# A change to a kernel

A Trainium2 kernel in Tile. Each change is traced through the code before it is run; then its result is given, and at the end why.

## The inputs

From the reference program:

~~~python
D_MODEL = 2048
BATCH = 1
SEQ = 256
DEPTH = 4
DEC_BATCH = 8
DEC_SEQ = 8
PAST_LEN = 2048
PAGE_SIZE = 128
N_MIXERS = 3
RMS_EPS = 1e-6
A_HEADS = 32
A_KV_HEADS = 4
A_HEAD_DIM = 64
A_GROUP = A_HEADS // A_KV_HEADS
A_Q_DIM = A_HEADS * A_HEAD_DIM
A_KV_DIM = A_KV_HEADS * A_HEAD_DIM
A_IN_DIM = 2 * A_Q_DIM + 2 * A_KV_DIM
WINDOW = 128
ATTN_BLOCK = 128
ROT_DIM = A_HEAD_DIM // 4
ROPE_THETA = 500000.0
CONV_WIDTH = 3
B_WIDTH = D_MODEL
B_IN_DIM = 4 * B_WIDTH
C_HEADS = 16
C_KEY_DIM = 128
C_VAL_DIM = D_MODEL // C_HEADS
C_F_DIM = C_HEADS * C_KEY_DIM
C_I_DIM = C_HEADS * C_VAL_DIM
C_IN_DIM = 2 * C_F_DIM + C_I_DIM + D_MODEL
C_CHUNK = 32
N_A_LAYERS = (DEPTH + 2) // 3
N_B_LAYERS = (DEPTH + 1) // 3
N_C_LAYERS = DEPTH // 3
kernel_name = "hybrid_swa_conv_hgrn2_step"
_drawn_inputs = setup_inputs
def setup_inputs(seed: int = 0) -> dict:
    key = jax.random.key(seed)
    ks = jax.random.split(key, 20)
    nrm = lambda k, shape, scale: jax.random.normal(k, shape, jnp.float32) * scale
    win_rows = min(WINDOW, PAST_LEN)
    return {
        "x_prompt": nrm(ks[0], (BATCH, SEQ, D_MODEL), 1.0),
        "x_sample": nrm(ks[1], (DEC_BATCH, DEC_SEQ, D_MODEL), 1.0),
        "cache_k": nrm(ks[2], (N_A_LAYERS, DEC_BATCH, win_rows, A_KV_HEADS, A_HEAD_DIM), 1.0),
        "cache_v": nrm(ks[3], (N_A_LAYERS, DEC_BATCH, win_rows, A_KV_HEADS, A_HEAD_DIM), 1.0),
        "state_conv": nrm(ks[4], (N_B_LAYERS, DEC_BATCH, CONV_WIDTH - 1, B_WIDTH), 1.0),
        "state_hgrn": nrm(ks[5], (N_C_LAYERS, DEC_BATCH, C_HEADS, C_KEY_DIM, C_VAL_DIM), 0.4),
        "ln_g": 1.0 + nrm(ks[6], (DEPTH, D_MODEL), 0.02),
        "final_g": 1.0 + nrm(ks[7], (D_MODEL,), 0.02),
        "a_w_in": nrm(ks[8], (N_A_LAYERS, D_MODEL, A_IN_DIM), D_MODEL ** -0.5),
        "a_w_out": nrm(ks[9], (N_A_LAYERS, A_Q_DIM, D_MODEL), A_Q_DIM ** -0.5),
        "a_sinks": nrm(ks[10], (N_A_LAYERS, A_HEADS), 0.5),
        "b_w_in": nrm(ks[11], (N_B_LAYERS, D_MODEL, B_IN_DIM), D_MODEL ** -0.5),
        "b_conv_w": nrm(ks[12], (N_B_LAYERS, CONV_WIDTH, B_WIDTH), CONV_WIDTH ** -0.5),
        "b_w_out": nrm(ks[13], (N_B_LAYERS, B_WIDTH, D_MODEL), B_WIDTH ** -0.5),
        "c_w_in": nrm(ks[14], (N_C_LAYERS, D_MODEL, C_IN_DIM), D_MODEL ** -0.5),
        "c_norm_g": 1.0 + nrm(ks[15], (N_C_LAYERS, C_VAL_DIM), 0.02),
        "c_w_out": nrm(ks[16], (N_C_LAYERS, C_I_DIM, D_MODEL), C_I_DIM ** -0.5),
        "c_lb_logits": nrm(ks[17], (DEPTH, C_F_DIM), 0.1),
    }
def setup_inputs(seed=0):
    import zlib
    import numpy as np
    out = dict(_drawn_inputs(seed))
    spreads = {}
    factors = {'final_g': 2.827, 'a_sinks': 5.093, 'c_norm_g': 6.044}
    for name, (base, spread) in spreads.items():
        noise = np.random.default_rng([zlib.crc32(name.encode()), seed]).standard_normal(out[name].shape)
        drawn = base * np.exp(spread * noise) if base else spread * noise
        out[name] = __import__('jax').numpy.asarray(drawn.astype(out[name].dtype))
    for name, factor in factors.items():
        out[name] = (out[name] * factor).astype(out[name].dtype)
    return out
~~~

## The kernel

This version passes the check below. Parts that the changes do not touch are left out, as marked.

~~~python
from collections import deque
from contextlib import ExitStack
import numpy as np
import concourse.bass as bass
from concourse import mybir
F = mybir.dt.float32
R = mybir.dt.float32r
I32 = mybir.dt.int32
ACTF = mybir.ActivationFunctionType
ALU = mybir.AluOpType
AX = mybir.AxisListType
D = 2048
NM = 16
TP = 256
NB = 8
TS = 8
NTOK = TP + NB * TS
KINDS = ["A", "B", "C", "A"]
EPS = 1e-6
BIG = 1.0e30
PV_LN, PV_FIN, PV_CONV, PV_LB, PV_NG = 0, 64, 80, 128, 192
PV_SINK, PV_SSINK, PV_W = 193, 257, 261
LA_MASK, LA_SMASK, LA_C, LA_S, LA_PM, LA_W, LA_KV, LA_BD = 0, 384, 648, 968, 1288, 1292, 1292, 1548
LC_CM, LC_CMS, LC_SC, LC_BM, LC_BU, LC_ATS, LC_W, LC_AT, LC_ATZ, LC_END = 0, 128, 192, 512, 516, 524, 652, 652, 1164, 1420
LW = 1932
class Pool:
    def __init__(self, pool, tag, cap, words):
        self.pool, self.tag, self.cap, self.words, self.used, self.n = pool, tag, cap, words, 0, 0
    def ok(self, n=1):
        return self.used + n <= self.cap
    def get(self, shape, dtype=F):
        assert self.ok(), self.tag
        size = 1
        for s in shape[1:]:
            size *= s
        assert size <= self.words, (self.tag, shape)
        self.used += 1
        self.n += 1
        flat = self.pool.tile([128, self.words], dtype, tag=self.tag, name=f"{self.tag}_{self.n}")
        ap = flat[0:shape[0], 0:size]
        if len(shape) > 2:
            names = "abcde"[: len(shape) - 1]
            ap = ap.rearrange(
                f"p ({' '.join(names)}) -> p {' '.join(names)}", **{n: s for n, s in zip(names, shape[1:])}
            )
        return ap
    def free(self, n=1):
        self.used -= n
        assert self.used >= 0
class Lanes:
    def __init__(self, names):
        self.q = {n: deque() for n in names}
        self.cur = {n: None for n in names}
        self.at = {n: 0 for n in names}
        self.now = 0
    def add(self, lane, gen):
        self.q[lane].append(gen)
    def pump(self):
        self.now += 1
        assert self.now < 100000, "the lanes wait for each other"
        for n in self.q:
            while self.at[n] <= self.now:
                if self.cur[n] is None:
                    if not self.q[n]:
                        break
                    self.cur[n] = self.q[n].popleft()
                try:
                    d = next(self.cur[n])
                    self.at[n] = self.now + d
                except StopIteration:
                    self.cur[n] = None
    def idle(self):
        return all(c is None for c in self.cur.values()) and not any(self.q.values())
RESERVE = 8
NORM_A = ((0, 0),)
Y = {"spt": 9, "spv": 7, "qk": 5, "pt": 9, "pv": 6, "nrm": 16}
def trunk_kernel(ctx, tc, ins, outs):
    nc = tc.nc
    M, V, A, G, SP = nc.tensor, nc.vector, nc.scalar, nc.gpsimd, nc.sync
    class T:
        @staticmethod
        def matmul(**kw):
            return tc.keep_in_program_order(M.matmul(**kw))
        @staticmethod
        def transpose(**kw):
            return tc.keep_in_program_order(M.transpose(**kw))
    def pool(name, bufs, **kw):
        return ctx.enter_context(tc.tile_pool(name=name, bufs=bufs, **kw))
# ... lines 89 to 91 left out
    sm = Pool(pool("sm", 4, space=bass.MemoryType.PSUM), "sm", 4, 512)
# ... lines 93 to 102 left out
    L = Lanes(["evac", "att0", "att1", "smp", "gpr", "s0l", "gla", "nrm", "zy"])
    ident = const.tile([128, 128], F, name="ident")
    ones = const.tile([128, 128], F, name="ones")
    pv = const.tile([128, PV_W], F, name="pv")
    lbA = const.tile([128, NM], F, name="lbA")
    lbB = const.tile([128, NM], F, name="lbB")
    nghalf = const.tile([128, 1], F, name="nghalf")
    rb = const.tile([128, NTOK], F, name="rb")
    nsink = const.tile([128, PV_W - PV_SINK], F, name="nsink")
    acc = const.tile([128, NTOK], F, name="acc")
    qzs = const.tile([128, 2, 128], F, name="qzs")
    scv = const.tile([128, NM, 2 * NB], F, name="scv")
    xs_dram = [dram.tile([128, NM, NTOK], F, name=f"xs{i}") for i in range(2)]
# ... lines 116 to 127 left out
    def w_dma(to):
        while wstate["dma"] < min(to, npieces):
            i = wstate["dma"]
            t = raw.get([128, 4, 256])
            SP.dma_start(out=t, in_=wsrc[i // 4][i % 4].rearrange("p (k c) -> p k c", k=4))
            rawt[i] = t
            wstate["dma"] += 1
    def w_split(to, pin=lambda i: i):
        while wstate["split"] < min(to, npieces):
            i = wstate["split"]
            t = rawt.pop(i)
            h = whp.get([128, 4, 256], R)
            l = wlp.get([128, 4, 256], R)
            pin(A.activation(out=h, in_=t, func=ACTF.Copy))
            pin(V.tensor_tensor(out=l, in0=t, in1=h.bitcast(F), op=ALU.subtract))
            raw.free()
            wht[i], wlt[i] = h, l
            wstate["split"] += 1
# ... lines 146 to 151 left out
        ps = [mm.get([128, NTOK]) for _ in range(2)]
        final = s == len(wsrc) - 1
        def order(k):
            if final and k >= 12:
                return [(kk, k // 2 - 6) for kk in range(12 + 2 * (k % 2), 14 + 2 * (k % 2))] if k < 16 else []
            return [(k, 0), (k, 1)]
# ... lines 158 to 179 left out
    def pin(ins):
        return tc.keep_in_program_order(ins)
    pinned = {}
    def run_first():
        ps = [[mm.get([128, NTOK]) for _ in range(2)] for _ in range(2)]
        rt, wt = {}, {}
        def load(s, kq, a, b):
            if (s, kq) not in rt:
                rt[s, kq] = raw.get([128, 4, 256])
            pin(SP.dma_start(out=rt[s, kq][:, a:b],
                             in_=wsrc[s][kq].rearrange("p (k c) -> p k c", k=4)[:, a:b]))
        def load_x(p, o):
            pin(SP.dma_start(out=xt[p][:, o], in_=ins["xT"][:, 2 * p + o.start:2 * p + o.stop, :]))
# ... lines 193 to 206 left out
        def tile_h(m):
            x = xt[m // 2][:, m % 2, :]
            g = pv[:, PV_LN + m:PV_LN + m + 1]
            h, l = hp.get([128, NTOK], R), hp.get([128, NTOK], R)
            pin(A.activation(out=h, in_=x, func=ACTF.Copy, scale=g))
            pin(V.scalar_tensor_tensor(out=l, in0=x, scalar=g, in1=h.bitcast(F), op0=ALU.mult, op1=ALU.subtract))
            hH[m], hL[m] = h, l
        def squares(p):
            if p == 0:
                sq.append(dyn.get([128, 2, NTOK]))
                t = sq[0]
            else:
                t = dyn.get([128, 2, NTOK])
            pinned["act"] = pin(A.activation(out=t, in_=xt[p], func=ACTF.Square))
            if p:
                pin(V.tensor_tensor(out=sq[0], in0=sq[0], in1=t, op=ALU.add))
                dyn.free()
            del xt[p]
            xo.free()
# ... lines 226 to 282 left out
        def out(s):
            for o in range(2):
                t = wk.get([128, NTOK])
                pin(A.activation(out=t, in_=ps[s][o], func=ACTF.Copy))
                mm.free()
                outs01.append(t)
# ... lines 289 to 293 left out
        pin(V.tensor_tensor(out=acc, in0=sq[0][:, 0, :], in1=sq[0][:, 1, :], op=ALU.add))
        dyn.free()
        return outs01[0:2], outs01[2:4]
    def wait(p, n=1):
        while not p.ok(n):
            yield 1
    def rsqrt(x, out, t, scratch_engine=None):
        V.tensor_scalar(out=out.bitcast(I32), in0=x.bitcast(I32), scalar1=1, scalar2=None,
                        op0=ALU.arith_shift_right)
        V.tensor_scalar(out=out.bitcast(I32), in0=out.bitcast(I32), scalar1=-1, scalar2=0x5F3759DF,
                        op0=ALU.mult, op1=ALU.add)
        V.tensor_scalar(out=x, in0=x, scalar1=-0.5, scalar2=None, op0=ALU.mult)
        for _ in range(3):
            V.tensor_tensor(out=t, in0=out, in1=out, op=ALU.mult)
            V.tensor_tensor(out=t, in0=t, in1=x, op=ALU.mult)
            V.scalar_tensor_tensor(out=out, in0=t, scalar=1.5, in1=out, op0=ALU.add, op1=ALU.mult)
# ... lines 310 to 312 left out
    def get_h(k):
        return (hH[k], hL[k]) if k in hH else None
    def get_y(k):
        return (yH[k // 2][:, k % 2, :], yL[k // 2][:, k % 2, :]) if (k in ydone) else None
    ydone = set()
    def make_h(p, li, o):
        m = 2 * p + o
        x = xt[p][:, o, :]
        g = pv[:, PV_LN + li * 16 + m:PV_LN + li * 16 + m + 1]
        h = hp.get([128, NTOK], R)
        l = hp.get([128, NTOK], R)
        A.activation(out=h, in_=x, func=ACTF.Copy, scale=g)
        V.scalar_tensor_tensor(out=l, in0=x, scalar=g, in1=h.bitcast(F), op0=ALU.mult, op1=ALU.subtract)
        hH[m], hL[m] = h, l
    def add_sq(p, o):
        m = 2 * p + o
        x = xt[p][:, o, :]
        if m == 0:
            A.activation(out=acc, in_=x, func=ACTF.Square)
        else:
            t = wk.get([128, NTOK])
            A.activation(out=t, in_=x, func=ACTF.Square)
            G.tensor_tensor(out=acc, in0=acc, in1=t, op=ALU.add)
            wk.free()
    def r_job(ticks=3):
        yield ticks
        yield from wait(sm)
        yield from wait(wk, 2)
        ps = sm.get([128, NTOK])
        T.matmul(out=ps, lhsT=ones, rhs=acc, start=True, stop=True)
        ms, t = wk.get([128, NTOK]), wk.get([128, NTOK])
        V.tensor_scalar(out=ms, in0=ps, scalar1=1.0 / D, scalar2=EPS, op0=ALU.mult, op1=ALU.add)
        sm.free()
        rsqrt(ms, rb, t)
        wk.free(2)
    def split_y(p, o, y):
        A.activation(out=yH[p][:, o, :], in_=y, func=ACTF.Copy)
        V.tensor_tensor(out=yL[p][:, o, :], in0=y, in1=yH[p][:, o, :].bitcast(F), op=ALU.subtract)
        ydone.add(2 * p + o)
    def evacuate(ps, words=NTOK):
        w = [wk.get([128, words]) for _ in range(2)]
        for o in range(2):
            V.tensor_tensor(out=w[o][:, 0:NTOK], in0=ps[o], in1=rb, op=ALU.mult)
            mm.free()
        return w
    def gate(w):
        t = wk.get([128, NTOK])
        A.activation(out=t, in_=w, func=ACTF.Tanh, scale=0.5)
        V.scalar_tensor_tensor(out=w, in0=t, scalar=1.0, in1=w, op0=ALU.add, op1=ALU.mult)
        wk.free()
# ... lines 363 to 394 left out
    def x_spill(p, n):
        yield 4
        SP.dma_start(out=xs_dram[n][:, 2 * p:2 * p + 2, :], in_=xt[p])
        del xt[p]
        xo.free()
    def x_back(p, src):
        yield 3
        yield from wait(xo)
        xt[p] = xo.get([128, 2, NTOK])
        SP.dma_start(out=xt[p], in_=src[:, 2 * p:2 * p + 2, :])
    def layer_a(li):
        j = li // 3
        lc = lcp.get([128, LW])
# ... lines 408 to 424 left out
        def prep():
            if j == 0:
                V.tensor_scalar(out=nsink, in0=pv[:, PV_SINK:PV_W], scalar1=-1.0, scalar2=None, op0=ALU.mult)
            V.tensor_tensor(out=rc, in0=rc, in1=rb, op=ALU.mult)
            V.tensor_tensor(out=rs, in0=rs, in1=rb, op=ALU.mult)
            yield 0
        free_out = wk.free if li == 0 else mm.free
        def rope(ps, free=mm.free):
            a, b = wk.get([128, NTOK]), wk.get([128, NTOK])
            V.tensor_tensor(out=a, in0=ps, in1=rc, op=ALU.mult)
            V.stream_shuffle(out=b, in_=ps, mask=[(i ^ 8) if i < 16 else i for i in range(32)])
            free()
            G.tensor_tensor(out=b, in0=b, in1=rs, op=ALU.mult)
            V.tensor_tensor(out=a, in0=a, in1=b, op=ALU.add)
            wk.free()
            return a
# ... lines 441 to 500 left out
        def att_unit(pr, gp, qd, ql):
# ... lines 502 to 504 left out
            P = {}
            blocks = (slice(0, 128), slice(128, 384))
            for o in range(2):
# ... lines 508 to 512 left out
                S = [[Sa[:, kv, :], Sb[:, kv, :]] for kv in range(2)]
# ... lines 514 to 592 left out
        def smp_job(pr):
            while not (kdone[0] and vdone[0]):
                yield 1
            for hb in range(2):
# ... lines 597 to 617 left out
                for b2 in range(2):
# ... lines 619 to 622 left out
                    S = sm.get([128, 272])
                    for bi in range(2):
                        b = b0 + bi
                        bd = bds[b % 3]
                        for kv in range(2):
                            s = slice(64 * kv, 64 * kv + 64)
                            G.tensor_copy(out=bd[s, s].rearrange("p (g t) -> p g t", g=8),
                                          in_=qs[s, pr, :, b * TS:(b + 1) * TS])
                    yield 2
                    for bi in range(2):
                        T.matmul(out=S[:, 136 * bi:136 * bi + 136], lhsT=bds[(b0 + bi) % 3],
                                 rhs=ck[:, b2, 136 * bi:136 * bi + 136], start=True, stop=True)
                    p = wk.get([128, 272])
                    ps = [p[:, 136 * bi:136 * bi + 136] for bi in range(2)]
# ... lines 637 to 653 left out
                    yield Y["spt"]
                    while not (sm.ok(2) and wk.ok(3)):
                        yield 1
                    pt, pn = sm.get([128, 2, 128]), sm.get([32, 128])
                    for bi in range(2):
                        T.transpose(out=pt[:, bi, :], in_=p[:, 144 * bi:144 * bi + 128], identity=ident)
                    T.transpose(out=pn, in_=p[:, 128 - 16 * b2:160 - 16 * b2], identity=ident)
                    wk.free()
                    pts, pm, ps = wk.get([128, 2, 128]), wk.get([32, 2, 128]), wk.get([96, 2, 128], R)
                    A.activation(out=pts, in_=pt, func=ACTF.Copy)
                    shape = [32, 2, 128]
                    V.tensor_tensor(out=pm, in0=pn.unsqueeze(1).to_broadcast(shape),
                                    in1=pmask[:, 2 * b2:2 * b2 + 2].unsqueeze(2).to_broadcast(shape), op=ALU.mult)
                    A.activation(out=ps[0:32], in_=pm, func=ACTF.Copy)
                    G.tensor_copy(out=ps[32:64], in_=ps[0:32].bitcast(F))
# ... lines 669 to 672 left out
                    op = sm.get([128, 2, 128])
                    T.matmul(out=op, lhsT=vn, rhs=ps, start=True, stop=False)
                    for bi in range(2):
                        T.matmul(out=op[:, bi, :], lhsT=cv[:, 2 * b2 + bi, :], rhs=pts[:, bi, :], start=False,
                                 stop=(bi == 1))
                    wk.free(3)
                    for kv in range(2):
                        s = slice(64 * kv, 64 * kv + 64)
                        A.activation(
                            out=qs[s, pr, :, b0 * TS:(b0 + 2) * TS].rearrange("p g (b t) -> p b g t", b=2),
                            in_=op[s, :, s].rearrange("p b (g t) -> p b g t", g=8), func=ACTF.Copy)
                    sm.free()
# ... lines 685 to 688 left out
        def z_evac(pr, gp):
            def job(ps):
                yield from wait(wk, 2)
                ws = evacuate(ps)
                for o in range(2):
                    yield from wait(wk)
                    gate(ws[o])
                while zout[0] >= 3:
                    yield 1
                zout[0] += 1
                L.add("zy", z_mult(4 * pr + gp, pr, gp, ws))
            return job
        def z_mult(u, pr, gp, ws):
            while u not in ot or not sdone[pr]:
                yield 1
            while not dyn.ok(2 if adone[0] == 8 else 9):
                yield 1
            yH[u], yL[u] = dyn.get([128, 2, NTOK], R), dyn.get([128, 2, NTOK], R)
# ... lines 707 to 720 left out
        def kHLdone():
            bg.free(4)
            lcp.free()
# ... lines 724 to 731 left out
        for pr in range(2):
            for gp in range(4):
                run_step(get_h, q_evac(pr, gp))
        for pr in range(2):
# ... lines 736 to 740 left out
    def free_h():
        hH.clear()
        hL.clear()
        hp.free(32)
    def layer_b(li):
        UW = 2 + TP + NB * (TS + 2)
        rb2 = []
        def prep():
            yield from wait(wk)
            rb2.append(wk.get([128, NTOK]))
            V.tensor_tensor(out=rb2[0], in0=rb, in1=rb, op=ALU.mult)
        def samples(t):
            return t[:, TP + 2:UW].rearrange("p (b t) -> p b t", b=NB)
        def by_b(t):
            return t[:, TP:NTOK].rearrange("p (b t) -> p b t", b=NB)
        def b_pair(p):
            st = {}
            def c_evac(ps):
                yield from wait(wk, 2)
                st["c"] = [wk.get([128, NTOK]) for _ in range(2)]
                for o in range(2):
                    V.tensor_tensor(out=st["c"][o], in0=ps[o], in1=rb2[0], op=ALU.mult)
                    mm.free()
            def x_evac(ps):
                for o in range(2):
# ... lines 766 to 771 left out
                    V.tensor_tensor(out=u[:, 2:TP + 2], in0=ps[o][:, 0:TP], in1=c[:, 0:TP], op=ALU.mult)
                    V.tensor_tensor(out=samples(u)[:, :, 2:TS + 2], in0=by_b(ps[o]), in1=by_b(c), op=ALU.mult)
                    mm.free()
                    wk.free()
# ... lines 776 to 782 left out
                    G.tensor_copy(out=ucp[:, m, 2:18].rearrange("p (b t) -> p b t", b=NB),
                                  in_=samples(u)[:, :, TS:TS + 2])
                    wk.free()
            def b_evac(ps):
                for o in range(2):
                    yield from wait(wk)
                    cv, b = st[o], wk.get([128, NTOK])
                    V.tensor_tensor(out=b, in0=ps[o], in1=rb, op=ALU.mult)
                    mm.free()
                    G.tensor_tensor(out=b[:, 0:TP], in0=b[:, 0:TP], in1=cv[:, 0:TP], op=ALU.mult)
                    G.tensor_tensor(out=by_b(b), in0=by_b(b), in1=samples(cv)[:, :, 0:TS], op=ALU.mult)
                    wk.free()
                    st[o] = b
# ... lines 796 to 800 left out
                for o in range(2):
                    w = ws[o]
                    yield from wait(wk)
                    gate(w)
                    V.scalar_tensor_tensor(out=w, in0=w, scalar=0.5, in1=st[o], op0=ALU.mult, op1=ALU.mult)
                    split_y(p, o, w)
                    wk.free(2)
                if p == 7:
                    yield 4
                    SP.dma_start(out=outs["conv"], in_=ucp)
                    wk.free(2)
            return c_evac, x_evac, b_evac, z_evac
        ucp = wk.get([128, NM, 18])
        L.add("evac", prep())
        for p in range(8):
            for e in b_pair(p):
                run_step(get_h, e)
        free_h()
        for p in range(8):
            run_step(get_y, out_evac(p, li))
    def layer_c(li):
        lc = lcp.get([128, LW])
        SP.dma_start(out=lc[:, 0:LC_W], in_=ins["const_c"])
        G.memset(lc[:, LC_AT:LC_END], 0.0)
        atts = [lc[:, LC_AT + 256 * i:LC_AT + 256 * i + 256].rearrange("p (u t) -> p u t", u=2) for i in range(2)]
        attss = [lc[:, LC_ATZ + 128 * i:LC_ATZ + 128 * i + 128] for i in range(2)]
        G.memset(qzs, 0.0)
        cmask = lc[:, LC_CM:LC_CM + 128].bitcast(I32)
        cmask_s = lc[0:64, LC_CMS:LC_CMS + 64].bitcast(I32)
        keep = lc[:, LC_SC:LC_SC + NTOK]
        bmask = lc[:, LC_BM:LC_BM + 4]
        umask = lc[:, LC_BU:LC_BU + NB]
        s0 = {}
        qs0 = {}
        on = {}
        done = set()
        def prep():
            yield from wait(wk, 2)
            e, t = wk.get([128, 4, NM]), wk.get([128, NM])
            lg = pv[:, PV_LB:PV_LB + 64].rearrange("p (l m) -> p l m", l=4)
            V.tensor_tensor(out=t, in0=lg[:, 0, :], in1=lg[:, 1, :], op=ALU.max)
            V.tensor_tensor(out=t, in0=t, in1=lg[:, 2, :], op=ALU.max)
            V.tensor_tensor(out=t, in0=t, in1=lg[:, 3, :], op=ALU.max)
            for i in range(4):
                V.tensor_tensor(out=e[:, i, :], in0=lg[:, i, :], in1=t, op=ALU.subtract)
            A.activation(out=e, in_=e, func=ACTF.Exp)
            V.tensor_tensor(out=t, in0=e[:, 0, :], in1=e[:, 1, :], op=ALU.add)
            V.tensor_tensor(out=t, in0=t, in1=e[:, 2, :], op=ALU.add)
            V.tensor_tensor(out=t, in0=t, in1=e[:, 3, :], op=ALU.add)
            V.reciprocal(out=t, in_=t)
            V.tensor_tensor(out=lbA, in0=e[:, 1, :], in1=e[:, 2, :], op=ALU.add)
            V.tensor_tensor(out=lbA, in0=lbA, in1=t, op=ALU.mult)
            V.tensor_scalar(out=lbB, in0=lbA, scalar1=-0.5, scalar2=0.5, op0=ALU.mult, op1=ALU.add)
            V.tensor_scalar(out=lbA, in0=lbA, scalar1=0.5, scalar2=0.5, op0=ALU.mult, op1=ALU.add)
            V.tensor_scalar(out=nghalf, in0=pv[:, PV_NG:PV_NG + 1], scalar1=0.5, scalar2=None, op0=ALU.mult)
            wk.free(2)
        def chunks(t, c):
            return t[:, 0:TP].rearrange("p (u c t) -> p u c t", u=2, c=4)[:, :, c, :]
        def c_pair(p):
            st = {}
            def load_s0(h):
                yield from wait(bg)
                s0[h] = bg.get([128, NB, 128])
                SP.dma_start(out=s0[h], in_=ins["s0"][h].rearrange("k b v -> k (b v)").rearrange(
                    "k (b v) -> k b v", b=NB))
            def q_evac(ps):
                L.add("smp", load_s0(2 * p))
                L.add("smp", load_s0(2 * p + 1))
                yield from wait(wk, 3)
                ws = evacuate(ps)
                for o in range(2):
                    yield from wait(wk)
                    gate(ws[o])
                    st["q", o] = ws[o]
            def f_evac(ps):
                yield from wait(wk, 5)
                ws = evacuate(ps, NTOK + NB * TS)
                for o in range(2):
                    h = 2 * p + o
# ... lines 880 to 889 left out
                    wk.free(2)
                    ki = f
                    V.tensor_scalar(out=ki, in0=f, scalar1=-1.0, scalar2=1.0, op0=ALU.mult, op1=ALU.add)
                    rP = wk.get([128, NTOK])
                    V.reciprocal(out=rP, in_=P)
                    V.tensor_tensor(out=ki, in0=ki, in1=rP, op=ALU.mult)
                    wk.free()
                    V.scalar_tensor_tensor(out=q, in0=q, scalar=0.5, in1=P, op0=ALU.mult, op1=ALU.mult)
                    st["k", o] = (kz, P)
            def i_evac(ps):
                yield from wait(wk, 2)
                ws = evacuate(ps, NTOK + NB * TS)
                for o in range(2):
                    L.add("gpr", gla_prep(2 * p + o, st["q", o], *st["k", o], ws[o]))
            return q_evac, f_evac, i_evac
        def gla_prep(h, q, ki, P, v):
            while not (tiny.ok()):
                yield 1
            fac = tiny.get([128, 48])
# ... lines 909 to 924 left out
            yield from wait(wk, 4 + RESERVE)
            ks, kE, mq, qE = wk.get([128, 8, 32]), wk.get([128, 8, 32]), wk.get([128, 2, 6, 32]), \
                wk.get([128, 4, 32])
            def bc(ap, n):
                return ap.unsqueeze(2).to_broadcast([128, n, 32])
            G.tensor_tensor(out=ks, in0=ki[:, 0:TP].rearrange("p (c t) -> p c t", c=8),
                            in1=bc(fac[:, 0:8], 8), op=ALU.mult)
            G.tensor_tensor(out=kE, in0=ks, in1=bc(fac[:, 26:34], 8), op=ALU.mult)
            G.tensor_tensor(out=qE, in0=q[:, 128:TP].rearrange("p (c t) -> p c t", c=4),
                            in1=bc(fe[:, 0:4], 4), op=ALU.mult)
            for u in range(2):
                qv = q[:, u * 128:(u + 1) * 128].rearrange("p (c t) -> p c t", c=4)
                G.tensor_tensor(out=mq[:, u, 0:3, :], in0=qv[:, 1:4, :], in1=bc(fq[:, u, 0:3], 3),
                                op=ALU.mult)
                G.tensor_tensor(out=mq[:, u, 3:5, :], in0=qv[:, 2:4, :], in1=bc(fq[:, u, 3:5], 2),
                                op=ALU.mult)
                G.tensor_copy(out=mq[:, u, 5, :], in_=qv[:, 3, :])
            L.add("s0l", inter(h, q))
            L.add("gla", gla(h, q, (ki, ks, kE, mq, qE, fac), v))
        def gla(h, q, kk, v):
            yield 4
            ki, ks, kE, mq, qE, fac = kk
            at, ats = atts[h % 2], attss[h % 2]
            V.tensor_tensor(out=v[:, NTOK:].rearrange("p (b t) -> p b t", b=NB),
                            in0=ki[:, TP:NTOK].rearrange("p (b t) -> p b t", b=NB),
                            in1=fac[:, 8:16].unsqueeze(2).to_broadcast([128, NB, TS]), op=ALU.mult)
            yield 4
            while not (sm.ok(2) and xo.ok(4) and wk.ok(1)):
                yield 1
            vk = xo.get([128, 2, 2, 128])
            pt = sm.get([128, 2, 2, 128])
            for u in range(2):
                T.transpose(out=pt[:, 0, u, :], in_=v[:, u * 128:(u + 1) * 128], identity=ident)
                T.transpose(out=pt[:, 1, u, :],
                            in_=kE[:, 4 * u:4 * u + 4, :].rearrange("p c t -> p (c t)"), identity=ident)
            A.activation(out=vk, in_=pt, func=ACTF.Copy)
            p2 = sm.get([128, 128])
            T.transpose(out=p2, in_=v[:, TP:], identity=ident)
            kv, vs = xo.get([128, 2, 2, 128], R), wk.get([128, 128])
            lo, hi = slice(0, 64), slice(64, 128)
            both = [64, 2, 128]
            pk, pv_ = (p2[x].unsqueeze(1).to_broadcast(both) for x in (hi, lo))
            A.activation(out=kv[hi, :, 0, :], in_=pk, func=ACTF.Copy)
            A.activation(out=kv[lo, :, 1, :], in_=pv_, func=ACTF.Copy)
            V.tensor_tensor(out=kv[lo, :, 0, :], in0=pk, in1=kv[hi, :, 0, :].bitcast(F), op=ALU.subtract)
            A.activation(out=kv[hi, :, 1, :], in_=pv_, func=ACTF.Copy)
            A.activation(out=vs, in_=p2, func=ACTF.Copy)
            for u in range(2):
                own, last = slice(32 * u, 32 * u + 32), slice(96 - 32 * u, 128 - 32 * u)
                A.activation(out=kv[last, u, 0, :], in_=p2[64 + 32 * u:96 + 32 * u], func=ACTF.Copy)
                V.tensor_tensor(out=kv[last, u, 1, :], in0=p2[own], in1=kv[own, u, 1, :].bitcast(F),
                                op=ALU.subtract)
            sm.free(2)
            wk.free(2)
            vb = []
            for u in range(2):
                t = xo.get([128, 4, 128], R)
                G.tensor_tensor(out=t, in0=kv[:, u, 1, :].bitcast(F).unsqueeze(1).to_broadcast([128, 4, 128]),
                                in1=umask[:, 4 * u:4 * u + 4].unsqueeze(2).to_broadcast([128, 4, 128]),
                                op=ALU.mult)
                vb.append(t)
            yield 2
            yield from wait(sm, 2)
            a, a2 = sm.get([128, 2, 128]), sm.get([128, 2, 192])
            for u in range(2):
                c = slice(u * 128, (u + 1) * 128)
                T.matmul(out=a[:, u, :], lhsT=ki[:, c], rhs=q[:, c], start=True, stop=True)
                T.matmul(out=a2[:, u, :], lhsT=ks[:, 4 * u:4 * u + 4, :].rearrange("p c t -> p (c t)"),
                         rhs=mq[:, u, :, :].rearrange("p c t -> p (c t)"), start=True, stop=True)
            V.copy_predicated(out=at, mask=cmask.unsqueeze(1).to_broadcast([128, 2, 128]), data=a)
            A.activation(out=at[0:32, :, 32:128], in_=a2[0:32, :, 0:96], func=ACTF.Copy)
            A.activation(out=at[32:64, :, 64:128], in_=a2[32:64, :, 96:160], func=ACTF.Copy)
            A.activation(out=at[64:96, :, 96:128], in_=a2[64:96, :, 160:192], func=ACTF.Copy)
            sm.free(2)
            wk.free(2)
            yield from wait(sm)
            b = sm.get([128, 320])
            T.matmul(out=b[:, 256:320], lhsT=ki[:, TP:NTOK + NB * TS], rhs=q[:, TP:NTOK], start=True, stop=True)
            for u in range(2):
                T.matmul(out=b[:, u * 128:(u + 1) * 128], lhsT=vk[:, 1, u, :], rhs=vk[:, 0, u, :], start=True,
                         stop=True)
            wk.free()
            yield from wait(wk)
            s1 = wk.get([128, 2, 128])
            V.copy_predicated(out=ats[0:64].rearrange("p (g t) -> p g t", g=4)[:, :, 0:16],
                              mask=cmask_s.rearrange("p (g t) -> p g t", g=4),
                              data=b[0:64, 256:320].rearrange("p (g t) -> p g t", g=4))
            A.activation(out=s1[:, 0, :], in_=b[:, 0:128], func=ACTF.Copy)
            V.scalar_tensor_tensor(out=s1[:, 1, :], in0=s1[:, 0, :], scalar=fac[:, 38:39], in1=b[:, 128:256],
                                   op0=ALU.mult, op1=ALU.add)
            sm.free()
            yield 4
            SP.dma_start(out=outs["hgrn_p"][h], in_=s1[:, 1, :])
            while h not in qs0:
                yield 1
            r = qs0.pop(h)
            yield from wait(sm)
            ob = sm.get([128, 3, 128])
            T.matmul(out=ob[:, 0, :], lhsT=at[:, 0, :], rhs=vk[:, 0, 0, :], start=True, stop=True)
            T.matmul(out=ob[:, 1, :], lhsT=at[:, 1, :], rhs=vk[:, 0, 1, :], start=True, stop=False)
            T.matmul(out=ob[:, 1, :], lhsT=qE.rearrange("p c t -> p (c t)"), rhs=s1[:, 0, :], start=False, stop=True)
            T.matmul(out=ob[:, 2, :], lhsT=ats, rhs=vs, start=True, stop=True)
            wk.free(4)
            xo.free()
            while not (wk.ok(2) and tiny.ok(3)):
                yield 1
            o, sq, ss = wk.get([128, 3, 128]), wk.get([128, 128]), tiny.get([128, 3])
            V.tensor_tensor(out=o[:, 2, :], in0=ob[:, 2, :], in1=r, op=ALU.add)
            A.activation(out=o[:, 0:2, :], in_=ob[:, 0:2, :], func=ACTF.Copy)
            for i in range(3):
                A.activation(out=sq, in_=ob[:, i, :] if i < 2 else o[:, 2, :], func=ACTF.Square,
                             accum_out=ss[:, i:i + 1])
            sm.free()
            wk.free(2)
            L.add("nrm", norm(h, o, ss))
            for u in range(2):
                yield from wait(sm)
                sp = sm.get([128, 4, 128])
                T.matmul(out=sp, lhsT=kv[:, u, 0, :], rhs=vb[u], start=True, stop=True)
                for i in range(4):
                    bb = 4 * u + i
# ... lines 1046 to 1054 left out
        def inter(h, q):
            while h not in s0:
                yield 1
            yield from wait(wk)
# ... lines 1059 to 1063 left out
            for g in range(4):
                c = slice(32 * g, 32 * g + 32)
                T.matmul(out=ps[c], lhsT=qz[:, c], rhs=s0[h][:, 2 * g:2 * g + 2, :], start=True, stop=True)
            V.tensor_scalar(out=r, in0=ps[:, 0, :], scalar1=bmask[:, 0:1], scalar2=None, op0=ALU.mult)
            V.scalar_tensor_tensor(out=r, in0=ps[:, 1, :], scalar=bmask[:, 1:2], in1=r, op0=ALU.mult, op1=ALU.add)
# ... lines 1069 to 1071 left out
        def norm(h, o, ss):
            r, t = tiny.get([128, 3]), tiny.get([128, 3])
            V.tensor_scalar(out=ss, in0=ss, scalar1=1.0 / 128, scalar2=EPS, op0=ALU.mult, op1=ALU.add)
            rsqrt(ss, r, t)
            for i in range(3):
# ... lines 1077 to 1084 left out
            for i in range(3):
                T.transpose(out=pt[:, i * 128:(i + 1) * 128], in_=o[:, i, :], identity=ident)
            A.activation(out=on[h // 2][:, h % 2, 0:TP], in_=pt[:, 0:TP], func=ACTF.Copy)
            A.activation(out=on[h // 2][:, h % 2, TP:NTOK].rearrange("p (g t) -> p g t", g=4),
# ... lines 1089 to 1092 left out
        def z_evac(p):
            def job(ps):
                yield from wait(wk, 2)
                ws = evacuate(ps)
                for o in range(2):
                    yield from wait(wk)
                    gate(ws[o])
                L.add("zy", z_mult(p, ws))
            return job
        def z_mult(p, ws):
            while not (2 * p in done and 2 * p + 1 in done):
                yield 1
            yield from wait(dyn, 2)
# ... lines 1106 to 1123 left out
            run_step(get_h, z_evac(p))
        free_h()
        for p in range(8):
            L.add("smp", x_back(p, xs_dram[0]))
        for p in range(8):
            run_step(get_y, out_evac(p, li))
    for p in range(8):
        xt[p] = xo.get([128, 2, NTOK])
    V.memset(ones, 1.0)
    A.dma_start(out=pv[:, 0:64], in_=ins["pv"][:, 0:64])
    warm = tiny.get([128, 8])
    A.activation(out=warm, in_=ones[:, 0:8], func=ACTF.Square)
    tiny.free()
    wps = sm.get([128, 128])
    for i in range(8):
        M.matmul(out=wps, lhsT=ones, rhs=ones, start=(i == 0), stop=(i == 7))
    sm.free()
    first = run_first()
    L.add("evac", r_job(6))
    sq_last = []
    for li, kind in enumerate(KINDS):
        {"A": layer_a, "B": layer_b, "C": layer_c}[kind](li)
        if li + 1 < len(KINDS):
            L.add("evac", r_job())
    while not L.idle():
        L.pump()
    r, t, x = tiny.get([128, 3]), tiny.get([128, 3]), tiny.get([128, 3])
    V.memset(x, 1.0)
    V.tensor_tensor(out=acc, in0=acc, in1=sq_last[0], op=ALU.add)
    sizes = [(0, 128), (128, 128), (256, 64)]
    ps = [sm.get([128, 1]) for _ in sizes]
    for a in (acc, sq_last[1]):
        for i, (c, n) in enumerate(sizes):
            T.matmul(out=ps[i][0:n], lhsT=a[:, c:c + n], rhs=ones[:, 0:1], start=(a is acc), stop=(a is not acc))
    for i, (c, n) in enumerate(sizes):
        V.tensor_scalar(out=x[0:n, i:i + 1], in0=ps[i][0:n], scalar1=1.0 / D, scalar2=EPS, op0=ALU.mult, op1=ALU.add)
    rsqrt(x, r, t)
    pr = sm.get([128, NTOK])
    for i, (c, n) in enumerate(sizes):
        T.matmul(out=pr[:, c:c + n], lhsT=r[0:n, i:i + 1].to_broadcast([n, 128]), rhs=ident[0:n, 0:n], start=True,
                 stop=True)
    for p in range(8):
        for o in (0, 1) if p == 0 else (slice(0, 2),):
            o = slice(o, o + 1) if p == 0 else o
            V.tensor_tensor(out=xt[p][:, o], in0=xt[p][:, o],
                            in1=pr.unsqueeze(1).to_broadcast([128, o.stop - o.start, NTOK]), op=ALU.mult)
            (SP if p % 2 else A).dma_start(out=outs["yT"][:, 2 * p + o.start:2 * p + o.stop, :], in_=xt[p][:, o])
def _steps(w, cols, rows=None):
    if rows is not None:
        w = w[rows]
    w = w[:, cols].reshape(4, 4, 128, -1, 256)
    return np.ascontiguousarray(w.transpose(3, 0, 2, 1, 4)).reshape(-1, 4, 128, 1024)
def _heads():
    i = np.arange(2048).reshape(2, 2, 8, 64)
    return i.transpose(0, 2, 1, 3).reshape(2048)
def _consts():
    inv = np.power(np.float32(500000.0), -np.arange(8, dtype=np.float32) * np.float32(2.0) / np.float32(16))
    pos = np.concatenate([np.arange(TP), np.tile(2048 + np.arange(TS), NB)]).astype(np.float32)
    ang = inv[:, None] * pos[None, :]
    c, s = np.cos(ang), np.sin(ang)
    a = np.zeros((128, LA_W), np.float32)
    q, k = np.arange(128)[:, None], np.arange(128)[None, :]
    ok0 = k <= q
    okp = k > q
    a[:, 0:384] = np.where(np.concatenate([ok0, okp, ok0], 1), 0.0, BIG)
    t = (np.arange(128) % TS)[:, None]
    new = np.arange(TS)[None, :] <= t
    a[:, LA_SMASK:LA_SMASK + 264] = np.where(np.concatenate([k > t, new, k > t], 1), 0.0, BIG)
    a[:, LA_PM:LA_PM + 4] = np.arange(128)[:, None] // TS == np.arange(4)[None, :]
    a[:, LA_C:LA_C + NTOK] = 1.0
    for h in (0, 64):
# ... lines 1195 to 1200 left out
    m[:, 0:128] = (i // 32 == o // 32) & (i <= o)
    m[0:64, 128:192] = ((i // TS == o // TS) & (i <= o))[0:64, 0:64]
    for n in range(2):
        m[64:128, LC_ATS + 64 * n:LC_ATS + 64 * n + 64] = np.eye(64)
    m[:, LC_BM:LC_BM + 4] = (i % 32) // TS == np.arange(4)[None, :]
    blk = i // 32
    for u in range(2):
        m[:, LC_BU + 4 * u:LC_BU + 4 * u + 4] = ((i % 32) // TS == np.arange(4)[None, :]) & (blk != 1 - u)
    m[:, 192:512] = np.concatenate([np.arange(TP) % 32 != 0, np.arange(NB * TS) % TS != 0])[None, :]
    return a, m, np.eye(128, dtype=np.float32)
def _layout(x_prompt, x_sample, cache_k, cache_v, state_conv, state_hgrn, ln_g, final_g, a_w_in, a_w_out, a_sinks,
            b_w_in, b_conv_w, b_w_out, c_w_in, c_norm_g, c_w_out, c_lb_logits):
    def feat(x):
        return x.reshape(-1, NM, 128).transpose(2, 0, 1).reshape(128, -1)
    x = np.concatenate([x_prompt.reshape(TP, D), x_sample.reshape(NB * TS, D)])
    hd = _heads()
    acols = np.concatenate([np.arange(2048, 2560), hd, 2560 + hd])
# ... lines 1218 to 1226 left out
    sinks = np.broadcast_to(a_sinks.reshape(1, 64), (128, 64))
    ss = np.repeat(a_sinks.reshape(2, 2, 16), TS, axis=2).transpose(2, 0, 1).reshape(128, 4)
    pv = np.concatenate([feat(ln_g), feat(final_g), feat(b_conv_w), feat(c_lb_logits), c_norm_g.reshape(128, 1),
                         sinks, ss], axis=1)
    ca, cc, ident = _consts()
    ck = cache_k.reshape(2, NB, 128, 2, 128)
    cv = cache_v.reshape(2, NB, 128, 2, 128)
    return {
# ... lines 1235 to 1244 left out
        "s0": state_hgrn.reshape(NB, 16, 128, 128).transpose(1, 2, 0, 3),
        "pv": pv, "const_a": ca, "const_c": cc, "ident": ident,
    }
_OUTS = {
    "yT": (128, NM, NTOK), "k_p": (2, 128, 2, 128), "v_p": (2, 128, 2, 128), "k_s": (2, 128, 2, NB * TS), "v_s": (2, 128, 2, NB * TS),
    "k_c": (2, 2, 128, 2, NB // 2, 120), "v_c": (2, 2, 120, NB, 128), "conv": (128, NM, 18),
    "hgrn_p": (16, 128, 128), "hgrn_s": (16, 128, NB, 128),
}
def _unlayout(r):
# ... lines 1254 to 1256 left out
    vc = r["v_c"].transpose(0, 3, 2, 1, 4).reshape(2, NB, 120, 4, 64)
    kn, vn = (r[n].reshape(2, 128, 2, NB, TS).transpose(0, 3, 4, 2, 1).reshape(2, NB, TS, 4, 64)
              for n in ("k_s", "v_s"))
    conv = r["conv"].transpose(2, 1, 0).reshape(18, D)
    return tuple(np.ascontiguousarray(a) for a in (
        y[:TP].reshape(1, TP, D), y[TP:].reshape(NB, TS, D), kp, vp,
        np.concatenate([kc, kn], axis=2), np.concatenate([vc, vn], axis=2),
        conv[:2].reshape(1, 1, 2, D), conv[2:].reshape(1, NB, 2, D), r["hgrn_p"].reshape(1, 1, 16, 128, 128),
        r["hgrn_s"].transpose(2, 0, 1, 3).reshape(1, NB, 16, 128, 128)))
def kernel(**inputs):
# ... lines 1267 to 1271 left out
    for name, a in _layout(**{n: np.asarray(v) for n, v in inputs.items()}).items():
        a = np.ascontiguousarray(a)
        arrays[f"in_{name}_dram"] = a
        ins[name] = nc.dram_tensor(f"in_{name}_dram", a.shape, mybir.dt.from_np(a.dtype), kind="ExternalInput").ap()
    for name, shape in _OUTS.items():
        outs[name] = nc.dram_tensor(f"out_{name}_dram", shape, F, kind="ExternalOutput").ap()
    with _tile.TileContext(nc, schedule_with_timeline_sim=True) as tc, ExitStack() as ctx:
        trunk_kernel(ctx, tc, ins, outs)
    r = _run(nc, [arrays], core_ids=[0])
    return _unlayout({name: r.results[0][f"out_{name}_dram"] for name in _OUTS})
~~~

## The check

Each version is built for the chip and then run in the instruction-level simulator with its race detector on. The run must end, and the outputs must be finite and agree with the reference within bounds. A version can fail by a data race, a semaphore race, a deadlock, NaN or inf, wrong values, a read of memory that it has not written, or a refusal by the build. The simulator fills memory that was never written with NaN and refuses most reads of bytes that still belong to an earlier tile. Tile gives a tile its slot at its first write; tiles of one tag take their slots in the order in which the code first writes them, while other ready work may be reordered; a deadlock over slots is found when the kernel is built.

## Change 1, to the kernel above

~~~diff
--- before.py
+++ after.py
@@ -984,31 +984,39 @@
                                 op=ALU.mult)
                 vb.append(t)
             yield 2
-            yield from wait(sm, 2)
-            a, a2 = sm.get([128, 2, 128]), sm.get([128, 2, 192])
+            yield from wait(sm)
+            ab = sm.get([128, 320])
+            a = ab[:, 0:TP].rearrange("p (u t) -> p u t", u=2)
             for u in range(2):
-                c = slice(u * 128, (u + 1) * 128)
-                T.matmul(out=a[:, u, :], lhsT=ki[:, c], rhs=q[:, c], start=True, stop=True)
-                T.matmul(out=a2[:, u, :], lhsT=ks[:, 4 * u:4 * u + 4, :].rearrange("p c t -> p (c t)"),
-                         rhs=mq[:, u, :, :].rearrange("p c t -> p (c t)"), start=True, stop=True)
-            V.copy_predicated(out=at, mask=cmask.unsqueeze(1).to_broadcast([128, 2, 128]), data=a)
-            A.activation(out=at[0:32, :, 32:128], in_=a2[0:32, :, 0:96], func=ACTF.Copy)
-            A.activation(out=at[32:64, :, 64:128], in_=a2[32:64, :, 96:160], func=ACTF.Copy)
-            A.activation(out=at[64:96, :, 96:128], in_=a2[64:96, :, 160:192], func=ACTF.Copy)
-            sm.free(2)
+                for c in range(4):
+                    x, t0 = slice(32 * c, 32 * c + 32), u * 128 + 32 * c
+                    T.matmul(out=a[x, u, x], lhsT=ki[:, t0:t0 + 32], rhs=q[:, t0:t0 + 32], start=True, stop=True)
+            for u in range(2):
+                for c in range(3):
+                    first_q = (0, 3, 5)[c]
+                    T.matmul(out=a[32 * c:32 * c + 32, u, 32 * c + 32:128], lhsT=ks[:, 4 * u + c, :],
+                             rhs=mq[:, u, first_q:first_q + 3 - c, :].rearrange("p c t -> p (c t)"), start=True, stop=True)
+            for u in range(2):
+                x, t0 = slice(32 * u, 32 * u + 32), TP + 32 * u
+                T.matmul(out=ab[x, TP:NTOK], lhsT=ki[:, t0:t0 + 32], rhs=q[:, TP:NTOK], start=True, stop=True)
+            for c in range(4):
+                x, y = slice(32 * c, 32 * c + 32), slice(32 * c + 32, 128)
+                V.copy_predicated(out=at[x, :, x], mask=cmask[x, x].unsqueeze(1).to_broadcast([32, 2, 32]), data=a[x, :, x])
+                if c < 3:
+                    A.activation(out=at[x, :, y], in_=a[x, :, y], func=ACTF.Copy)
+            V.copy_predicated(out=ats[0:64].rearrange("p (g t) -> p g t", g=4)[:, :, 0:16],
+                              mask=cmask_s.rearrange("p (g t) -> p g t", g=4),
+                              data=ab[0:64, 256:320].rearrange("p (g t) -> p g t", g=4))
+            sm.free()
             wk.free(2)
             yield from wait(sm)
-            b = sm.get([128, 320])
-            T.matmul(out=b[:, 256:320], lhsT=ki[:, TP:NTOK + NB * TS], rhs=q[:, TP:NTOK], start=True, stop=True)
+            b = sm.get([128, 256])
             for u in range(2):
                 T.matmul(out=b[:, u * 128:(u + 1) * 128], lhsT=vk[:, 1, u, :], rhs=vk[:, 0, u, :], start=True,
                          stop=True)
             wk.free()
             yield from wait(wk)
             s1 = wk.get([128, 2, 128])
-            V.copy_predicated(out=ats[0:64].rearrange("p (g t) -> p g t", g=4)[:, :, 0:16],
-                              mask=cmask_s.rearrange("p (g t) -> p g t", g=4),
-                              data=b[0:64, 256:320].rearrange("p (g t) -> p g t", g=4))
             A.activation(out=s1[:, 0, :], in_=b[:, 0:128], func=ACTF.Copy)
             V.scalar_tensor_tensor(out=s1[:, 1, :], in0=s1[:, 0, :], scalar=fac[:, 38:39], in1=b[:, 128:256],
                                    op0=ALU.mult, op1=ALU.add)
@@ -1148,19 +1156,21 @@
     while not L.idle():
         L.pump()
     r, t, x = tiny.get([128, 3]), tiny.get([128, 3]), tiny.get([128, 3])
-    V.memset(x, 1.0)
     V.tensor_tensor(out=acc, in0=acc, in1=sq_last[0], op=ALU.add)
-    sizes = [(0, 128), (128, 128), (256, 64)]
-    ps = [sm.get([128, 1]) for _ in sizes]
+    ps = sm.get([128, 3])
     for a in (acc, sq_last[1]):
-        for i, (c, n) in enumerate(sizes):
-            T.matmul(out=ps[i][0:n], lhsT=a[:, c:c + n], rhs=ones[:, 0:1], start=(a is acc), stop=(a is not acc))
-    for i, (c, n) in enumerate(sizes):
-        V.tensor_scalar(out=x[0:n, i:i + 1], in0=ps[i][0:n], scalar1=1.0 / D, scalar2=EPS, op0=ALU.mult, op1=ALU.add)
+        for i, c in enumerate((0, 128, 192)):
+            T.matmul(out=ps[:, i:i + 1], lhsT=a[:, c:c + 128], rhs=ones[:, 0:1], start=(a is acc and i == 0),
+                     stop=(a is not acc and i == 2), skip_group_check=True)
+    wps = sm.get([128, 128])
+    for i in range(9):
+        T.matmul(out=wps, lhsT=ones, rhs=ones, start=(i == 0), stop=(i == 8))
+    sm.free()
+    V.tensor_scalar(out=x, in0=ps, scalar1=1.0 / D, scalar2=EPS, op0=ALU.mult, op1=ALU.add)
     rsqrt(x, r, t)
     pr = sm.get([128, NTOK])
-    for i, (c, n) in enumerate(sizes):
-        T.matmul(out=pr[:, c:c + n], lhsT=r[0:n, i:i + 1].to_broadcast([n, 128]), rhs=ident[0:n, 0:n], start=True,
+    for i, (c, n) in enumerate([(0, 128), (128, 128), (256, 64)]):
+        T.matmul(out=pr[:, c:c + n], lhsT=r[:, i:i + 1].to_broadcast([128, 128]), rhs=ident[:, 128 - n:128], start=True,
                  stop=True)
     for p in range(8):
         for o in (0, 1) if p == 0 else (slice(0, 2),):
~~~

### Trace

1. The hunks in order.
- Hunk 1a (`gla`): the `sm` tiles `a` [128,2,128] and `a2` [128,2,192] become one tile `ab` [128,320]; `a` is a view of its columns 0..255; `wait(sm)` and `sm.free()` drop to one.
- Hunk 1b: 8 diagonal matmuls, 6 off-diagonal ones, 2 sample ones, each 32 partitions of output in `ab`.
- Hunk 1c: evacuation per block into `at`; the `ats` `copy_predicated` moves up and reads `ab[0:64, 256:320]`; `b` shrinks to [128,256].
- Hunk 2a (tail): `V.memset(x, 1.0)` removed; three `ps` tiles become one [128,3]; windows start at 0, 128, 192; one `start` only.
- Hunk 2b: new `wps` tile with 9 matmuls of `ones`; one `tensor_scalar` over all of `x`.
- Hunk 2c: `pr` matmuls use `r[:, i:i + 1]` on 128 partitions and `ident[:, 128 - n:128]`.

2. Size and slots in `gla`. `ab` holds 320 fp32 = 1280 bytes, inside one 2 KiB bank and under `words` = 512. Counts: one `get`, one `free` for `ab`; the same for `b`. `ab` is first written by TensorE and released after its vector and scalar readers; `b` is written later in program order. With 4 slots and one fewer held at this point, no new slot cycle forms. The two `wk.free` calls stay where they were.

3. Diagonal blocks. u=0, c=0: `a[0:32, 0, 0:32]` = `ki[:, 0:32]`.T @ `q[:, 0:32]`. u=0, c=2: partitions 64..95, columns 64..95, t0=64. u=1, c=3: partitions 96..127, `ab` columns 128+96..255, t0=224, tokens 224..255. The old full matmul gave element (i,o) = ki token u·128+i against q token u·128+o, and the mask `(i // 32 == o // 32) & (i <= o)` kept only these blocks. Values agree.

4. Off-diagonal blocks. `mq[:, u]` rows 0:3 are query chunks 1..3, rows 3:5 are chunks 2..3, row 5 is chunk 3.
- c=0: `mq[:, u, 0:3]`, 96 columns, into columns 32..127; old source `a2[0:32, :, 0:96]`.
- c=1: `first_q`=3, slice 3:5, 64 columns, into 64..127; old source `a2[32:64, :, 96:160]`.
- c=2: `first_q`=5, slice 5:6, 32 columns, into 96..127; old source `a2[64:96, :, 160:192]`.
`lhsT=ks[:, 4 * u + c, :]` is the chunk that gave partitions 32c..32c+31 of `a2`. Widths and contents match in all three.

5. Do the repeated `start=True` flags in one bank destroy earlier blocks? The Trainium skill, "PSUM — Partial Sum Buffer", states that the first flag clears the written-bits of the bank on the quadrants written and leaves the data. All 16 matmuls are single, `start=True, stop=True`, on disjoint regions, so nothing accumulates and the cleared bits cost nothing.

6. Are outputs at partitions 32, 64, 96 legal, and do they collide? The Trainium skill, "TensorE: Matmul & The Clock Gate", says an output at partitions 32j..32j+31 selects column tile j, with positions 0/32/64/96, and reports a 4×4 packing. Both operands span 128 partitions from 0, so all share one row tile and differ only by column tile, which may share a bank. The readers on vector and scalar touch the same tile and Tile serializes same-bank pairs of engines within a tensor.

7. Reads of `ab` against writes. Quadrant 0: columns 0..31 and 32..127 per u, read by `a[x, :, x]` and `a[x, :, y]`, both written. Quadrant 2: 64..95 and 96..127, written. Quadrant 3: only 96..127 is read, `if c < 3` skips the empty slice. The lower-left blocks are never written and never read; in `at` they keep the zeros of `G.memset(lc[:, LC_AT:LC_END], 0.0)`. For `copy_predicated`, `at[x, :, x]` and `cmask[x, x]` both start at partition 32c, so the two SBUF operands agree; `data` is the single PSUM input.

8. Samples. u=0: `ab[0:32, 256:320]` from `ki[:, 256:288]`; u=1: `ab[32:64, 256:320]` from `ki[:, 288:320]`, each against 64 columns of `q`. That fills exactly `ab[0:64, 256:320]`, equal to rows 0..63 of the old product. The old rows 64..127 of `b[:, 256:320]` had no printed reader. The moved write to `ats` still follows, in trace order, the previous reader of the same parity (`lhsT=ats` of head h-2, same lane) and precedes this head's reader.

9. Tail accumulation. Order: (acc, col 0, start), (acc, col 1), (acc, col 2), then `sq_last[1]` on columns 0, 1, 2. The first matmul writes 128 partitions, so bits clear over the whole bank on four quadrants. Columns 1 and 2 find clear bits and overwrite; the second pass finds set bits and adds. This depends on the start matmul running first: `T.matmul` wraps each in `tc.keep_in_program_order`, and the Trainium skill, "PSUM — Partial Sum Buffer", states that matmuls start and complete in program order and names this idiom for groups on disjoint columns. `wps` is another live tile, hence another bank, so its `start` does not reach `ps`. `skip_group_check=True` addresses the group check; its definition is not among the printed lines.

10. Windows. `a[:, 192:320]` ends at NTOK=320, in bounds provided `sq_last[1]` is 320 wide; its producer is left out, and the old code read it to column 320. All 128×3 elements of `ps` are written, so `x` is fully written by `tensor_scalar` before `rsqrt`; the removed memset only filled `x[64:128, 2]`, now covered by tokens 256..319. Besides write order on `x`, it was the tile's first write and so took its slot; the `tensor_scalar` is now the first write and takes it instead.

11. `pr`. i=0: `ident[:, 0:128]`, out[m,j] = r[j,0], tokens 0..127. i=1: tokens 128..255. i=2: `ident[:, 64:128]`, out[m,j] = r[64+j, 2]; partition p of column 2 is token 192+p, so 64+j is token 256+j, landing in `pr[:, 256:320]`. Rows 0..63 multiply zeros and are finite, since they hold real sums plus EPS.

12. Tail slots. `ps`, `wps`, then `sm.free()`, then `pr`: peak count 2 by the counter, 3 tiles at most against 4 slots; the old tail held 4. `wps` has no reader and is released after its last matmul. It reads `ones`, written by `V.memset(ones, 1.0)`. Sums reach 9·128, finite.

13. Weighing. Indices, coverage and slot counts close in both hunks, and no fault certain on any schedule appears. The riskiest new access is the accumulation into `ps[:, i:i + 1]` with one start, closed by `start=(a is acc and i == 0)` on a 128-partition write issued first through `tc.keep_in_program_order`. The residual risk is a refusal over the group flags or a column tile. The version is expected to pass.

Verdict before the run: it passes the check (chance of passing: 82 in 100).

### Result

The version passed the check.

## Why change 1 passed

A near version read memory that it had not written, or went out of bounds:

~~~text
RuntimeError: Attempt to read data for psum tensor sm_127_11453 (id: 267) accessed memory that's potentially conflicting with
  - sm_123_11339 (line 39, 
~~~

From that version to this one:

~~~diff
--- before.py
+++ after.py
@@ -826,6 +826,4 @@
         attss = [lc[:, LC_ATZ + 128 * i:LC_ATZ + 128 * i + 128] for i in range(2)]
         G.memset(qzs, 0.0)
-        for c in range(3):
-            G.memset(lc[32 * c:32 * c + 32, LC_CM + 32 * c + 32:LC_CM + 128], 1.0)
         cmask = lc[:, LC_CM:LC_CM + 128].bitcast(I32)
         cmask_s = lc[0:64, LC_CMS:LC_CMS + 64].bitcast(I32)
@@ -1001,6 +999,10 @@
             for u in range(2):
                 x, t0 = slice(32 * u, 32 * u + 32), TP + 32 * u
-                T.matmul(out=ab[x, t0:t0 + 32], lhsT=ki[:, t0:t0 + 32], rhs=q[:, t0:t0 + 32], start=True, stop=True)
-            V.copy_predicated(out=at, mask=cmask.unsqueeze(1).to_broadcast([128, 2, 128]), data=a)
+                T.matmul(out=ab[x, TP:NTOK], lhsT=ki[:, t0:t0 + 32], rhs=q[:, TP:NTOK], start=True, stop=True)
+            for c in range(4):
+                x, y = slice(32 * c, 32 * c + 32), slice(32 * c + 32, 128)
+                V.copy_predicated(out=at[x, :, x], mask=cmask[x, x].unsqueeze(1).to_broadcast([32, 2, 32]), data=a[x, :, x])
+                if c < 3:
+                    A.activation(out=at[x, :, y], in_=a[x, :, y], func=ACTF.Copy)
             V.copy_predicated(out=ats[0:64].rearrange("p (g t) -> p g t", g=4)[:, :, 0:16],
                               mask=cmask_s.rearrange("p (g t) -> p g t", g=4),
~~~

`gla` now fills `ab` in 32-partition blocks, so part of the tile is never written: per `u`, the six blocks below the diagonal of `a`, and `ab[64:128, 256:320]`. The rule, from the check's description and the message, is that most reads may cover only bytes written under the tile's own name; a fresh `sm` tile still holds an earlier tile's bytes.

The near version read `data=a` whole, and its sample matmul wrote only `ab[x, t0:t0 + 32]`, two of the four 32×32 blocks of `ab[0:64, 256:320]` that the `ats` copy reads. The message reports a read of sm_127_11453 conflicting with sm_123_11339, four gets earlier in a pool of four. The reader is likely the `data=a` copy, first in program order; the message does not name it. A zero mask evidently did not excuse the read. In the original kernel, full 128-partition matmuls wrote all of `a` and `b[:, 256:320]`.

This version reads only `a[x, :, x]` and, under `if c < 3`, `a[x, :, y]`, which are the blocks of the 8 and 6 matmuls; `out=ab[x, TP:NTOK]` fills all of `ab[0:64, 256:320]`. On the chip the masked-off stale values would likely never reach `at` (not run).

The trace in hindsight. Steps 7 and 8 decided it: each read of `ab` was matched to a matmul that writes it (step 7 does not list quadrant 1, whose columns 32..63 and 64..127 are also written), and the near version failed exactly where that match was missing. Step 9 rested on the unprinted meaning of `skip_group_check=True`, step 10 on the left-out producer of `sq_last[1]`, step 12 on no `sm` tile being held by left-out lines. The result settles for the build and the simulator that the group flags and the outputs at partitions 32, 64 and 96 are accepted, and that the single `start` into `ps` sums correctly; the chip was not run.

To carry over. When a full matmul into a PSUM tile is replaced by block matmuls, list the written blocks and check that every reader's access pattern, the `data` of a masked `copy_predicated` included, stays inside them.
